# A change to a kernel

A Trainium2 kernel in raw Bass. Each change is traced through the code before it is run; then its result is given, and at the end why.

## The inputs

From the reference program:

~~~python
D_MODEL = 1024
BATCH = 1
SEQ = 512
DEPTH = 1
GRID_W = 64
CTX_LEN = 256
D_FF = 2816
MACARON_WEIGHT = 0.5
S5_WIDTH = 512
S5_GROUP = 16
S5_GROUPS = S5_WIDTH // S5_GROUP
S5_STATE = 64
GLA_HEADS = 4
GLA_DK = 64
GLA_DV = 128
GLA_KEY = GLA_HEADS * GLA_DK
GLA_VAL = GLA_HEADS * GLA_DV
GLA_GATE_RANK = 16
GLA_GATE_NORM = 16.0
GLA_CHUNK = 64
N_DIR = 2
N_BRANCH = 2
N_MOD = 9
RMS_EPS = 1e-6
D_IN = S5_WIDTH + 2 * GLA_KEY + 2 * GLA_VAL + N_DIR * GLA_GATE_RANK + N_BRANCH * D_MODEL
kernel_name = 'hybrid_s5_gla_macaron_dit_layer'
f32 = jnp.float32
~~~

The reference program's inputs, by name, type and shape:

~~~text
x: float32 [1, 512, 1024]
c: float32 [1, 1024]
ctx: float32 [1, 256, 1024]
c_ctx: float32 [1024]
ada_w: float32 [1, 1024, 9216]
ada_b: float32 [1, 9216]
ffn1_norm: float32 [1, 1024]
ffn1_w_gate: float32 [1, 1024, 2816]
ffn1_w_up: float32 [1, 1024, 2816]
ffn1_w_down: float32 [1, 2816, 1024]
mix_norm: float32 [1, 1024]
w_in: float32 [1, 1024, 4128]
s5_lambda_re: float32 [1, 2, 32, 64]
s5_lambda_im: float32 [1, 2, 32, 64]
s5_log_dt: float32 [1, 2, 32]
s5_b_re: float32 [1, 2, 32, 64, 16]
s5_b_im: float32 [1, 2, 32, 64, 16]
s5_c_re: float32 [1, 2, 32, 16, 64]
s5_c_im: float32 [1, 2, 32, 16, 64]
s5_d: float32 [1, 512]
s5_glu_w: float32 [1, 512, 512]
s5_glu_b: float32 [1, 512]
s5_out: float32 [1, 512, 1024]
gla_gate_up: float32 [1, 2, 16, 256]
gla_gate_b: float32 [1, 2, 256]
gla_norm: float32 [1, 512]
gla_out: float32 [1, 512, 1024]
w_o: float32 [1, 1024, 1024]
ffn2_norm: float32 [1, 1024]
ffn2_w_gate: float32 [1, 1024, 2816]
ffn2_w_up: float32 [1, 1024, 2816]
ffn2_w_down: float32 [1, 2816, 1024]
final_norm: float32 [1024]
~~~

## The kernel

This version passes the check below. Parts that the changes do not touch are left out, as marked.

~~~python
from contextlib import ExitStack
import math
import numpy as np
import concourse.bass as bass
from concourse import mybir
F32 = mybir.dt.float32
F32R = mybir.dt.float32r
I32 = mybir.dt.int32
ALU = mybir.AluOpType
ACT = mybir.ActivationFunctionType
AX = mybir.AxisListType
P = 128
D = 1024
KD = D // P
FF = 2816
NL, NC = 512, 256
NT = NL + NC
EPS = 1e-6
G, GC, SP5 = 32, 16, 64
W5 = G * GC
NDIR = 2
DG = NDIR * G
# ... lines 23 to 34 left out
SEG = 4
# ... lines 36 to 41 left out
    def __init__(self, jobs, tiles, side, late=False):
        self.jobs, self.step = jobs, 2 if side else 1
# ... lines 44 to 55 left out
        self.reps, self.tiles, self.side, self.segs, self.units, self.jobs = reps, tiles, side, segs, units, jobs
# ... lines 57 to 61 left out
def _parts(spec):
    parts, segs, units, jobs = [], 0, 0, 0
    for reps, tiles, side, late in spec:
        p = Part(reps, tiles, side, late, segs, units, jobs)
        parts.append(p)
        segs, units, jobs = segs + reps, units + reps * p.useg, jobs + reps * p.jseg
# ... lines 68 to 74 left out
LAST_ORDER = [("down", 0, e) for e in range(KD)] + [("down", 1, e) for e in range(LAST_AHEAD)] + [("sum", 0, 0)] +\
    [("down", 1, e) for e in range(LAST_AHEAD, KD)] + [("sum", 1, 0)]
# ... lines 77 to 83 stand in the diff
RAW_BLOCK = {"p1": (0, 0), "p4": (1, 1), "p2": (0, 1)}
SUMS = ("p7", "p5", "p6", "p3")
SUMS_FOR = {"p7": 1, "p6": 4, "p5": 4, "p3": 4}
BY_DVE = ("p6", "p5")
LEAD = 5
CTX_LAG = 2
# ... lines 90 to 97 stand in the diff
    return 2 if g < ADA_BOTH else 1
def ada_added(g, k):
# ... lines 100 to 103 left out
def fold_width(g):
    return D if ada_vecs(g) == 2 else D // 2
def folds_made(g):
    return FOLDS * (g - ADA_START)
# ... lines 108 to 119 stand in the diff
        table[name] = n
        n += count
    table["end"] = n
_number(UNIT, [("ffn1", FFN_UNITS - 2), ("q0", 1), ("q1", 1), ("glr", 1), ("k", 2), ("v", 4), ("u", 4), ("r", 4),
# ... lines 124 to 129 left out
GLA_JOBS = sum(count for _, _, count in GLA_ORDER)
Y_JOBS = 4
Y_BUFFERS = 6
MERGE_ORDER = [("y", 0), ("y", 1), ("mb", 0), ("y", 2), ("mb", 1), ("mb", 2), ("y", 3), ("mb", 3), ("yt", 0), ("mb", 4), ("yt", 1),
# ... lines 134 to 140 stand in the diff
              ("end", 0)])
NADA = 9 * KD
# ... lines 143 to 194 left out
    for _ in range(_count):
# ... lines 196 to 203 left out
    for name, count, jobs in (("k", 2, JOB["k"]), ("q0", 1, JOB["q0"]), ("glr", 1, JOB["glr"]), ("q1", 1, JOB["q1"]), ("v", 4, JOB["v"]),
                              ("ga", 8, JOB["ga"]), ("wo", 4, JOB["wo"])):
# ... lines 206 to 223 left out
        return Seg(JOB["ffn1"] + tail.jobs, tail.tiles, tail.side, tail.late).gu(2 + v)
# ... lines 225 to 233 left out
def build(nc, a, out):
# ... lines 235 to 242 left out
    def place(name, shape, dt, at=None):
        size = int(np.prod(shape[1:])) * 4
        off = top[0] if at is None else at
        t = nc.alloc_sbuf_tensor_at(name, shape, dt, offset=off)
        if at is None:
            top[0] += (size + 63) // 64 * 64
        assert off + size <= nc.sbuf_usable_end, (name, off + size)
        return t
    KB = 1024
    w_raw = place("w_raw", [P, SLOTS, 1024], F32)
    w_hi_at = top[0]
    w_hi = place("w_hi", [P, SLOTS, 1024], F32R)
    w_lo_at = top[0]
    w_lo = place("w_lo", [P, SLOTS, 1024], F32R)
    h_at = top[0]
    h_hi = place("h_hi", [P, KD, NT], F32R)
    h_lo = place("h_lo", [P, KD, NT], F32R)
    x_at = top[0]
    x = place("x", [P, KD, NT], F32)
    ident = place("ident", [P, P], F32)
    ones = place("ones", [P, P], F32)
    vt = place("vt", [P, P], F32)
    mod = place("mod", [P, NADA, 2], F32)
    amul = place("amul", [P, 3, KD, 2], F32)
    cs = place("cs", [P, KD, 2], F32)
    fold_ones = place("fold_ones", [P, FOLD_BLOCKS], F32)
    eps = place("eps", [P, 1], F32)
# ... lines 270 to 273 left out
    gn_in = place("gn_in", [4, P], F32)
    gn = place("gn", [P, 4], F32)
    dg5 = place("dg5", [P, G // 4], F32)
    strip_eye = place("strip_eye", [P, GC], F32)
    root = place("root", [P, NT // P], F32)
    decay = place("decay", [P, 2, 12], F32)
    oms = place("oms", [P, 16], F32)
    scratch_at = top[0]
# ... lines 282 to 289 left out
    s5_at = top[0] - 2 * NT * 4
    ada_at = (nc.sbuf_usable_end - 4 * (ADA_RING + 2) * D) // 64 * 64
    ada_w = place("ada_w", [P, ADA_RING, D], F32, at=ada_at)
    ada_acc = place("ada_acc", [P, 2, D], F32, at=ada_at + 4 * ADA_RING * D)
    vecs = place("vecs", [P, P], F32, at=ada_at + 4 * ADA_RING * D)
# ... lines 295 to 352 left out
    mb = place("mb", [P, KD, NL], F32, at=h_at + 16 * KB)
    yb_hi = place("yb_hi", [P, 4, NL], F32R, at=h_at + 32 * KB)
    yb_lo = place("yb_lo", [P, 4, NL], F32R, at=h_at + 40 * KB)
    gate_a = place("gate_a", [P, KD, NL], F32, at=scratch_at)
# ... lines 357 to 375 stand in the diff
        s5p[0] += (int(np.prod(shape[1:])) * 4 + 63) // 64 * 64
        assert s5p[0] <= ada_at, name
        return t
    bm = prep("bm", [P, NDIR, 8, GC])
# ... lines 380 to 390 left out
    cms = prep("cms", [P, NDIR, 8, GC])
    s5t_at = s5p[0]
    bp = prep("bp", [P, 4, CH, GC])
    cp = prep("cp", [P, 2, 4, 9, GC])
# ... lines 395 to 400 stand in the diff
    st_at = s5_at + 2 * NT * 4
    tx_hi = place("tx_hi", [P, 2, HK, HT], F32R, at=st_at)
    tx_lo = place("tx_lo", [P, 2, HK, HT], F32R, at=st_at + 8 * KB)
    part_sb = place("part_sb", [P, 2, 3, HT], F32, at=st_at + 16 * KB)
# ... lines 405 to 420 left out
    ps = nc.alloc_psum_tensor("ps", [P, 8, 512], F32)
    def lat(j):
        return ps[:, 2 * (j % 4), :]
    def ctx_(j):
        return ps[:, 2 * (j % 4) + 1, :]
# ... lines 426 to 436 left out
    def odd_bank(n, b):
        return ps[:, 4 * n + 1 + 2 * b, :].rearrange("p (k c) -> p k c", c=HT)
    def two(t, b):
        return t[:, 2 * b:2 * b + 2, :]
    def lam_p(c):
# ... lines 442 to 447 stand in the diff
        return part.late and f == part.tiles - 1
    def both(j, n):
        return ps[:, 2 * (j % 4):2 * (j % 4) + 2, 0:n]
# ... lines 451 to 486 left out
    with ExitStack() as es:
        def sem(name):
            return es.enter_context(nc.semaphore(name))
        job_done = sem("job_done")
        slot_read = [sem(f"slot_read{s}") for s in range(4)]
        w_here = [sem(f"w_here{s}") for s in range(4)]
        w_split = sem("w_split")
# ... lines 494 to 502 stand in the diff
        consts = sem("consts")
        small_in = sem("small_in")
        vec_in = sem("vec_in")
# ... lines 506 to 508 left out
        s5_in_used = sem("s5_in_used")
        x_here = [sem(f"x_here{t}") for t in range(6)]
# ... lines 511 to 517 stand in the diff
        act_hi_ok = sem("act_hi_ok")
# ... lines 519 to 546 left out
        xn_ok = sem("xn_ok")
        h_hi_ok = sem("h_hi_ok")
        h_ok = sem("h_ok")
        dve_own = sem("dve_own")
# ... lines 551 to 611 left out
        def wait_read(eng, j):
            if j >= 4:
                eng.wait_ge(slot_read[j % 4], j // 4)
        def was_read(eng, j):
            eng.wait_ge(slot_read[j % 4], j // 4 + 1)
        def is_done(eng, j):
            eng.wait_ge(job_done, j + 1)
# ... lines 619 to 637 left out
        def ada_src(g, k):
            return a["ada_w"][0][P * k:P * k + P, g * D:g * D + D]
# ... lines 640 to 643 left out
        def _(sp):
            def unit(n, src, view):
                s = n % 4 if isinstance(n, int) else None
                sp.wait_ge(w_split, n + 1)
                sp.dma_start(view, src).then_inc(w_here[s], 16)
            def raw(s, k, c):
                return w_raw[:, s, 0:k * c].rearrange("p (k c) -> p k c", k=k)
            def ada_tile(g, k, first=False):
# ... lines 652 to 654 left out
                sp.dma_start(ada_w[:, s, :], ada_src(g, k)).then_inc(ada_here[s], 16)
            for t in range(4):
# ... lines 657 to 669 stand in the diff
                for d in range(NDIR):
                    for q, name in enumerate(("s5_b_re", "s5_b_im")):
# ... lines 672 to 677 left out
            def ffn(first, pre, parts, with_ada):
# ... lines 679 to 681 left out
                def seg(part, i):
# ... lines 683 to 685 left out
                    f0 = part.segs * SEG
# ... lines 687 to 699 stand in the diff
                            for k in ((0,), (1,), (), (), (), (), (), (2, 3, 4))[v]:
                                ada_tile(ADA_MIX + 1, k)
                    for v in range(part.downs):
                        if part.segs + i == 0:
# ... lines 704 to 708 left out
                        sp.dma_start(raw(s, tiles, c), wd_src[:, bass.ds(i * SEG + f0, tiles), c * v:c * v + c])\
                            .then_inc(w_here[s], 16)
# ... lines 711 to 823 left out
            for st, (kind, nth) in enumerate(STAGES):
                for v in range(2):
# ... lines 826 to 830 left out
                    else:
                        k0 = SEG + 2 * nth
# ... lines 833 to 840 left out
        def _(pool):
# ... lines 842 to 859 left out
            def split_low_rank(n):
                s, c = n % 4, KD * 2 * RANK
                pool.wait_ge(w_here[s], 16 * (n // 4 + 1))
# ... lines 863 to 869 left out
                pool.tensor_tensor(side[:, 0, :, :], src, hi.bitcast(F32), ALU.subtract).then_inc(w_split, 1)
            def ffn(units, jobs, parts_, fresh):
                def seg(part, i):
                    js = Seg(jobs + part.jobs, part.tiles, part.side)
# ... lines 874 to 884 stand in the diff
                            pool.wait_ge(job_done, i * part.jseg + (user + 1))
# ... lines 886 to 891 left out
            while n < UNIT["ffn2"]:
                if n == UNIT["k"]:
                    pool.wait_ge(h_ok, KD + 3)
# ... lines 895 to 925 left out
        def _(pe):
# ... lines 927 to 942 left out
            def wv(s, k, c):
# ... lines 944 to 983 stand in the diff
                pe.wait_ge(root_inv, 1)
# ... lines 985 to 1010 stand in the diff
                if v % 2 == 0:
# ... lines 1012 to 1068 left out
            def spread(o, tiles, made):
# ... lines 1070 to 1085 left out
            def first_jobs(units, jobs):
# ... lines 1087 to 1095 left out
                for h, c in enumerate(HALF):
# ... lines 1097 to 1110 left out
                    if h == 0:
                        half_spread(1)
                        pe.wait_ge(w_split, units + 7)
                        wait_read(pe, jobs + 2)
# ... lines 1115 to 1117 left out
            def ffn(units, jobs, parts, n, norms, act_base):
                two = n == NT
                def seg(part, i):
                    tiles = part.tiles
                    u0 = units + part.units
                    un = i * part.useg + u0
# ... lines 1124 to 1130 stand in the diff
                        for r, st in enumerate((wl, wh)):
                            for q in range(2):
                                pe.matmul((lat, ctx_)[q](js.gu(v))[:, 0:384], st[:, k, :],
                                          h_hi[:, k, 384 * q:384 * q + 384], start=(k == 0 and r == 0), stop=False)
                    def joint_lo(v, k):
                        pe.wait_ge(h_ok, KD * norms + k + 1)
                        wh = wv((u0 + v) % 4, KD, P)[0]
                        for q in range(2):
                            last = pe.matmul((lat, ctx_)[q](js.gu(v))[:, 0:384], wh[:, k, :],
# ... lines 1140 to 1158 stand in the diff
                                first_jobs(un, js.jobs)
# ... lines 1160 to 1678 left out
        def _(act):
            own = [0]
            def link(ins):
                own[0] += 1
                ins.then_inc(act_own, 1)
                act.wait_ge(act_own, own[0])
# ... lines 1685 to 1687 left out
            for name, n in rows:
                src = a[name]
                while len(src.shape) > 1:
# ... lines 1691 to 1733 stand in the diff
                act.activation(s5t[:, 9, :], s5t[:, 6, :], ACT.Sin).then_inc(s5_act, 1)
                link(act.activation(s5t[:, 10, :], s5t[:, 6, :], ACT.Abs))
                act.activation(s5t[:, 11, :], s5t[:, 10, :], ACT.Sin, bias=halfpi[:, :], scale=-1.0).then_inc(s5_act, 1)
            def s5_side(i, f, j):
                act.wait_ge(b_out, i * 64 + 16 * (f + 1))
                if f == 0:
                    cv = ctx_(j).rearrange("p (d q c) -> p d q c", d=NDIR, q=2)
                    for o, q, sg in ((cm, 0, nsgn), (cms, 1, sgn)):
                        act.activation(o[:, :, :, :].rearrange("p d g c -> p d (g c)"), cv[:, :, q, :], ACT.Copy,
                                       scale=sg[:, 0:1])
# ... lines 1744 to 1780 left out
            def ffn(jobs, parts, n, act_base, blocks_of_h=None, tile_hi=None):
                def seg(part, i):
                    js = Seg(jobs + part.jobs, part.tiles, part.side)
                    g = ADA_START + part.segs + i
                    for f in range(part.tiles):
# ... lines 1786 to 1808 left out
                        act.wait_ge(gu_ok, i * SEG + (act_base + part.segs * SEG + f + 1))
                        act.activation(dst, src, ACT.Copy).then_inc(act_hi_ok, 1)
# ... lines 1811 to 1821 left out
                        fold_copies_again(g)
# ... lines 1823 to 1834 stand in the diff
            act.wait_ge(small_in, 16 * SMALL)
            act.activation(s5t[:, 1, :], s5t[:, 0, :], ACT.Exp).then_inc(s5_act, 1)
            ffn(JOB["ffn1"], PARTS1, NT, 0)
# ... lines 1838 to 1845 left out
            act.activation(root[:, 0:4], rows_lat(), ACT.Sqrt, bias=eps[:, :], scale=1.0 / D).then_inc(root_lat, 1)
# ... lines 1847 to 1868 left out
            def evac_tokens(j, dst, n, rows, scale=1.0):
                is_done(act, j)
                ins = act.activation(w_major(dst[:, 0:NL]), row_major(lat(j)[0:rows, :]), ACT.Copy, scale=scale)
                if n == NT:
                    ins = act.activation(dst[:, NL:NT], ctx_(j)[0:rows, 0:NC], ACT.Copy)
# ... lines 1874 to 1889 left out
            def softplus(p):
# ... lines 1891 to 1894 left out
                act.activation(g[:, :].rearrange("p (b c) -> p b c", b=2), both(GJ["z", p], 384), ACT.Abs,
                               bias=vt[:, 124 + 2 * (p % 2) + p // 2:125 + 2 * (p % 2) + p // 2]).then_inc(z_abs, 1)
# ... lines 1897 to 2112 left out
            def group(q):
# ... lines 2114 to 2119 left out
                def quarter(n):
                    t, h, src = quarters_of(q)[n]
                    c = slice(HT * h, HT * h + HT)
                    if q % 2 == 0:
                        if n < 3:
                            act.wait_ge(quarter_ok, 3 * q + n + 1)
                        else:
                            product_done(act, q, 6)
                        if n == 0 and m:
                            act.wait_ge(gated_ok, 4 * m)
                        act.activation(silu[:, t, c], src, ACT.Silu).then_inc(silu_ok, 1)
                    else:
                        act.wait_ge(gated_ok, 4 * m + n + 1)
                        act.activation(act_hi[:, 2 * (m % 2) + t, c], src, ACT.Copy).then_inc(gated_hi, 1)
# ... lines 2134 to 2176 left out
        def _(dve):
            own = [0]
            def link(ins):
                own[0] += 1
                ins.then_inc(dve_own, 1)
                dve.wait_ge(dve_own, own[0])
            TT, TS, STT = dve.tensor_tensor, dve.tensor_scalar, dve.scalar_tensor_tensor
            dve.memset(sgn[0:64, :], -1.0).then_inc(consts, 1)
            dve.memset(sgn[64:128, :], 1.0).then_inc(consts, 1)
            dve.memset(nsgn[0:64, :], 1.0).then_inc(consts, 1)
            dve.memset(nsgn[64:128, :], -1.0).then_inc(consts, 1)
            dve.memset(dg5[:, :], 0.0).then_inc(consts, 1)
            dve.memset(cs_wide[:, :, :], 0.0).then_inc(consts, 1)
            link(dve.memset(fold_ones[:, :], 0.0))
# ... lines 2191 to 2198 stand in the diff
                dve.sem_inc(c_out[q], 16)
# ... lines 2200 to 2212 stand in the diff
                link(TS(f[7], f[5], 1.0 / TWO_PI, ROUND, ALU.mult, ALU.add))
                link(TS(f[7], f[7], -ROUND, None, ALU.add))
                link(STT(f[6], f[7], -PI_1, f[5], ALU.mult, ALU.add))
                link(STT(f[6], f[7], -PI_2, f[6], ALU.mult, ALU.add))
                link(STT(f[6], f[7], -PI_3, f[6], ALU.mult, ALU.add))
                TS(th, f[6], PI_MAX, -PI_MAX, ALU.min, ALU.max).then_inc(s5_dve, 1)
# ... lines 2219 to 2295 left out
            def s5_lags(i, h, j, read):
# ... lines 2297 to 2307 left out
                STT(kf[:, 7, :], strip_eye[:, :], dg5[:, b:b + 1], kf[:, 7, :], ALU.mult, ALU.add).then_inc(k_ok, 1)
            def ada_add(g, k):
                s = k % ADA_RING
                tile = ada_w[:, s, :]
                dve.wait_ge(ada_here[s], (g - ADA_START) * (16 * KD // ADA_RING) + 16 * (k // ADA_RING + 1))
                for v in range(ada_vecs(g)):
                    acc = ada_vec(g, v)
                    if k == 0:
                        TS(acc, tile, cs[:, k, v:v + 1], None, ALU.mult).then_inc(acc_ok, 1)
                    else:
                        dve.wait_ge(acc_ok, ada_added(g, k - 1) + v + 1)
                        STT(acc, tile, cs[:, k, v:v + 1], acc, ALU.mult, ALU.add).then_inc(acc_ok, 1)
# ... lines 2320 to 2331 stand in the diff
                other = ada_vec(g, 1) if ada_vecs(g) == 2 else t[:, w:D]
# ... lines 2333 to 2351 left out
            def scale_cols(q, g_row):
                n = ada_vecs(3 * q + 1)
                STT(amul[:, q, :, 0:n], mod[:, 24 * q + 8:24 * q + 16, 0:n], 1.0,
                    vt[:, g_row:g_row + 8].unsqueeze(2).to_broadcast([P, 8, n]), ALU.add, ALU.mult).then_inc(cols_ok, 1)
# ... lines 2356 to 2370 left out
            def norm(q, n):
# ... lines 2372 to 2374 left out
                def xn(k):
                    if k >= 2:
                        dve.wait_ge(h_ok, KD * q + k - 1)
                    for c, v in parts:
                        ins = STT(gu[:, k % 2, c], x[:, k, c], amul[:, q, k, v:v + 1], rstd(j, c), ALU.mult, ALU.mult)
# ... lines 2380 to 2385 left out
                for k in range(KD):
# ... lines 2387 to 2390 left out
                    for c, v in parts:
                        ins = STT(h_lo[:, k, c], gu[:, k % 2, c], mod[:, 24 * q + k, v:v + 1],
# ... lines 2393 to 2716 left out
            def norm_mixer():
# ... lines 2718 to 2729 left out
                def xn_ctx(k):
                    if k >= 2:
                        dve.wait_ge(hc_ok, k - 1)
                    STT(gu[:, k % 2, c], x[:, k, c], amul[:, 1, k, 1:2], rstd_ctx(), ALU.mult, ALU.mult).then_inc(xnc_ok, 1)
                xn_ctx(0)
                for k in range(KD):
                    if k + 1 < KD:
                        xn_ctx(k + 1)
                    dve.wait_ge(xnc_ok, k + 1)
# ... lines 2739 to 2785 stand in the diff
            s5_angle()
            ffn(JOB["ffn1"], PARTS1, NT, 0, 0)
            norm_mixer()
            def take_logits(p):
# ... lines 2790 to 2794 left out
                dve.sem_inc(slot_read[j % 4], 1)
# ... lines 2796 to 2814 left out
            def masked(p):
# ... lines 2816 to 2820 left out
                for hp in range(2):
                    ins = dve.copy_predicated(at_sb[:, hp, :, :],
# ... lines 2823 to 2952 left out
            dve.tensor_copy(hb[:, :, :], xs[:, NC // CH - 1:NC // CH - 1 + LCH, G:DG][:, ::-1, :]).then_inc(states_ok, 1)
            def yb_low(c):
                dve.wait_ge(ybh_ok, c + 1)
# ... lines 2956 to 2962 stand in the diff
                yb_low(c)
            for t in range(4):
                take_mb(t)
            for c in range(4):
                dve.wait_ge(yh_ok, c + 1)
                TT(y_lo[:, c, :], turned(c), y_hi[:, c, :].bitcast(F32), ALU.subtract).then_inc(yl_ok, 1)
                if c % 2:
                    dve.wait_ge(yl_ok, c + 1)
                    dve.sem_inc(slot_read[MJ["yt", c // 2] % 4], 1)
# ... lines 2972 to 2975 left out
            def ya_low(c):
                j = MJ["glu", c]
                dve.wait_ge(yah_ok, c + 1)
                TT(ya_lo[:, c, :], lat(j), ya_hi[:, c, :].bitcast(F32), ALU.subtract).then_inc(slot_read[j % 4], 1)
# ... lines 2980 to 2988 left out
            def m_low(t):
                dve.wait_ge(mh_ok, t + 1)
                j = JOB["ma"] + t
                TT(m_lo[:, t, :], lat(j), m_hi[:, t, :].bitcast(F32), ALU.subtract).then_inc(m_ok, 1)
                dve.wait_ge(m_ok, t + 1)
# ... lines 2994 to 3000 stand in the diff
                    m_low(t - 1)
# ... lines 3002 to 3107 left out
~~~

## The check

Each version is built for the chip and then run in the instruction-level simulator with its race detector on. The run must end, and the outputs must be finite and agree with the reference within bounds. A version can fail by a data race, a semaphore race, a deadlock, NaN or inf, wrong values, a read of memory that it has not written, or a refusal by the build. The simulator fills memory that was never written with NaN and refuses most reads of bytes that still belong to an earlier tile.

## Change 1, to the kernel above

~~~diff
--- before.py
+++ after.py
@@ -77,7 +77,9 @@
 LAST_BANKS = (4, 6, 2, 0)
 FFN2_JOBS = SEG0_JOBS + KD * (PAIRS - 1) + len(LAST_ORDER)
 HT = NL // 2
-PLAIN = KD // 2
+PLAIN = 5
+QUARTERS = 4
+QW = D // QUARTERS
 HK = KD // 2
 PRODUCTS = ("p1", "p7", "p6", "p4", "p5", "p2", "p3")
 NPROD = len(PRODUCTS)
@@ -90,8 +92,7 @@
 T_ORDER = (0, 1, 3, 2)
 T_BANKS = (1, 1, 1, 0)
 ADA_START = 2
-ADA_RING0, ADA_RING = 6, 2
-ADA_EARLY = 4
+ADA_RING = 2
 ADA_MIX = 7
 ADA_BOTH = 5
 def ada_vecs(g):
@@ -108,12 +109,14 @@
 def is_folded(g):
     return ADA_START < g < ADA_MIX
 STRIP = 32
-JOINT_FROM = 2
+JOINT = 3
 def ada_acc0(g):
     return 1 if g > ADA_MIX else 0
 def ada_summed(nth):
     return ADA_START if nth == 0 else None if nth == 1 else ADA_START + nth - 1
 UNIT, JOB = {}, {}
+def x_job(t):
+    return JOB["x_first"] + t if t < 4 else JOB["x_rest"] + t - 4
 def _number(table, parts):
     n = 0
     for name, count in parts:
@@ -134,7 +137,7 @@
                ("mb", 5), ("mb", 6), ("glu", 0), ("glu", 1), ("glu", 2), ("glu", 3), ("mb", 7)]
 def y_load(h, b):
     return 2 * b + h
-_number(JOB, [("vec", 1), ("x", KD), ("spread", 1), ("row1", 1), ("col1", 1), ("row0", 1), ("col0", 1), ("lam", 1), ("skip", 1),
+_number(JOB, [("x_first", 4), ("vec", 1), ("x_rest", 2), ("skip", 3), ("spread", 1), ("open", 1),
               ("ffn1", FFN1_JOBS), ("norm1", 0), ("q0", 1), ("q1", 1), ("glr", 1), ("k", 2), ("z0", 1), ("z1", 1),
               ("v", 4), ("u0", 1), ("vt", 6), ("gla", GLA_JOBS), ("chunks", 23), ("gb", 6), ("ga", 8), ("merge", len(MERGE_ORDER)),
               ("ma", KD), ("wo", KD), ("ada7", 1), ("wo_b", 4), ("ffn2", FFN2_JOBS),
@@ -357,19 +360,14 @@
     m_hi = place("m_hi", [P, KD, NL], F32R, at=scratch_at)
     m_lo = place("m_lo", [P, KD, NL], F32R, at=v_at + 8 * KB)
     x_in = place("x_in", [P, 6, D], F32, at=h_at)
-    ada_w0 = place("ada_w0", [P, ADA_RING0, D], F32, at=h_at + 24 * KB)
-    ada_hi = place("ada_hi", [P, ADA_EARLY, D], F32, at=w_hi_at)
-    ada_lo = place("ada_lo", [P, ADA_EARLY, D], F32, at=w_lo_at)
-    ada_last = place("ada_last", [P, KD - ADA_RING0, D], F32, at=scratch_at + 24 * KB)
+    quarter_at = ((h_at + 32 * KB, h_at + 40 * KB), (scratch_at + 32 * KB, scratch_at + 24 * KB), (ada_at, scratch_at + 40 * KB))
+    ada_q = [[place(f"ada_q{b}_{g}", [P, KD, QW], F32, at=quarter_at[b][g]) for g in range(2)] for b in range(3)]
     squares = place("squares", [P, 6, D], F32, at=scratch_at)
     scaled = place("scaled", [P, KD, NT], F32, at=scratch_at)
-    ada_row = place("ada_row", [P, 2, D // 4], F32, at=ada_at + 4 * ADA_RING * D)
+    ada_row = place("ada_row", [P, 2, 2 * QW], F32, at=ada_at + 4 * ADA_RING * D)
     cs_wide = place("cs_wide", [P, KD, STRIP], F32, at=ada_at + 4 * ADA_RING * D + 4 * KB)
-    assert scratch_at + 32 * KB <= s5_at
-    def first_tile(g, k):
-        if g:
-            return (ada_hi, ada_lo)[k // ADA_EARLY][:, k % ADA_EARLY, :]
-        return ada_w0[:, k, :] if k < ADA_RING0 else ada_last[:, k - ADA_RING0, :]
+    def quarter_tile(g, q):
+        return ada_q[q if q < 3 else 1][g]
     s5p = [s5_at]
     def prep(name, shape):
         t = place(name, shape, F32, at=s5p[0])
@@ -395,6 +393,7 @@
     ptmp = prep("ptmp", [P, 4, 9, GC])
     bt_sb = prep("bt_sb", [P, 4, P])
     s5t = place("s5t", [P, 16, DG], F32, at=s5t_at)
+    assert scratch_at + 48 * KB <= s5t_at
     lam_in = place("lam_in", [DG, 2, P], F32, at=s5t_at + 4 * KB)
     out_sb = place("out_sb", [P, 4, D], F32, at=h_at)
     xg = place("xg", [P, KD, NL], F32, at=h_at + 16 * KB)
@@ -442,6 +441,12 @@
         return ps[:, 2 * c + 1, :].rearrange("p (k g) -> p k g", g=DG)
     def scan_part(c, shape):
         return ps[:, 5 + 2 * c, 0:int(np.prod(shape))].rearrange("p (k g) -> p k g", g=DG)
+    def lam_cols(q):
+        return ctx_(JOB["open"])[:, P + DG * q:P + DG * q + DG]
+    def gn_cols():
+        return ctx_(JOB["open"])[:, 2 * P:2 * P + 4]
+    def open_cols(q):
+        return ctx_(JOB["open"])[:, 8 * q:8 * q + 8].rearrange("p (g c v) -> p g c v", g=2, c=2)
     def turned(c):
         return (lat, ctx_)[c % 2](MJ["yt", c // 2])
     def by_banks(part, f):
@@ -494,9 +499,12 @@
         hi_made = sem("hi_made")
         ada_here0 = [[sem(f"ada_first{g}_or_gate{g}_{k}") for k in range(KD)] for g in range(2)]
         gate_a_in, gate_b_in = ada_here0
-        GATE_IN = 2 * 16
+        def gate_loaded(t):
+            return 2 * 16 if t < QUARTERS else 16
         ada_here = [sem(f"ada_here{s}") for s in range(ADA_RING)]
+        row_made = sem("row_made")
         row_ok = sem("row_ok")
+        cols_made = sem("cols_made")
         acc_ok = sem("acc_ok")
         fold_copied = sem("fold_copied")
         folded = sem("folded")
@@ -511,7 +519,6 @@
         ms_ok = sem("ms_ok")
         root_ok = sem("root_ok")
         root_inv = sem("root_inv")
-        shift_ok = sem("shift_ok")
         silu_c = sem("silu_c")
         cols_ok = sem("cols_ok")
         gu_ok = sem("gu_ok")
@@ -657,13 +664,22 @@
                 sp.dma_start(x_in[:, t, :], a["x"][0, P * t:P * t + P, :]).then_inc(x_here[t], 16)
             for t in range(2):
                 sp.dma_start(x_in[:, 4 + t, :], a["ctx"][0, P * t:P * t + P, :]).then_inc(x_here[4 + t], 16)
-            for k in range(KD):
-                sp.dma_start(first_tile(1, k), ada_src(1, k)).then_inc(ada_here0[1][k], 16)
             first_src = [a[w][0].rearrange("(k p) c -> p k c", p=P) for w in ("ffn1_w_gate", "ffn1_w_up")]
-            sp.dma_start(raw(0, KD, P), first_src[0][:, :, 0:P]).then_inc(w_here[0], 16)
-            for k in range(KD):
-                sp.dma_start(first_tile(0, k), ada_src(0, k)).then_inc(ada_here0[0][k], 16)
-            sp.dma_start(raw(1, KD, P), first_src[1][:, :, 0:P]).then_inc(w_here[1], 16)
+            def first_unit(v):
+                sp.dma_start(raw(v, KD, P), first_src[v % 2][:, :, P * (v // 2):P * (v // 2) + P]).then_inc(w_here[v], 16)
+            ada_cols_src = a["ada_w"][0].rearrange("(k p) c -> p k c", p=P)
+            def quarter(q):
+                for g in (1, 0):
+                    c = g * D + q * QW
+                    sp.dma_start(quarter_tile(g, q)[:, :, :], ada_cols_src[:, :, c:c + QW]).then_inc(ada_here0[g][q], 16)
+            first_unit(0)
+            quarter(0)
+            first_unit(1)
+            first_unit(2)
+            quarter(1)
+            quarter(2)
+            sp.wait_ge(row_made, 2)
+            quarter(3)
             def s5_batch(i):
                 sp.wait_ge(s5_in_used, i + 1)
                 gs = bass.ds(i * 8, 8)
@@ -687,13 +703,15 @@
                     if part.side:
                         s5_batch(i)
                     for v in range(2 * tiles):
-                        if with_ada and part.segs + i == 0 and v < 2:
+                        if with_ada and part.segs + i == 0 and v < JOINT:
                             continue
                         s = (u0 + v) % 4
                         sp.wait_ge(w_split, n + (v + 1))
                         sp.dma_start(raw(s, KD, P), gu_src[v % 2][:, :, bass.ds(i * (SEG * P) + (f0 + v // 2) * P, P)])\
                             .then_inc(w_here[s], 16)
                         if with_ada and part.segs + i == 0:
+                            if v == 3:
+                                sp.wait_ge(row_made, 3)
                             for k in ((), (), (), (0, 1), (), (2, 3), (4,), (5, 6))[v]:
                                 ada_tile(ADA_START, k, k < ADA_RING)
                         if not with_ada and part.segs + i == 0:
@@ -874,11 +892,7 @@
                     for v in range(part.useg):
                         n = units + part.units + v
                         pool.wait_ge(w_here[n % 4], i * (4 * part.useg) + 16 * (n // 4 + 1))
-                        if fresh and n < 4:
-                            is_done(pool, JOB["row1"])
-                            if n == 2:
-                                pool.wait_ge(h_ok, KD)
-                        else:
+                        if not fresh or n >= 4:
                             user = js.gu(v - 4) if v >= 4 else js.jobs - KD + 2 * v + 1
                             if not fresh and part.segs + i == 0 and v < 4:
                                 user = JOB["wo_b"] + v
@@ -944,40 +958,41 @@
                 return [w[:, s, 0:k * c].rearrange("p (k c) -> p k c", k=k) for w in (w_hi, w_lo)]
             def transpose(o, i):
                 return pe.transpose(o, i, ident[0:i.shape[0], 0:i.shape[0]])
-            pe.wait_ge(consts, 10)
-            pe.wait_ge(vec_in, 16 * 9)
-            transpose(lat(JOB["vec"])[:, 0:P], vecs[:, :]).then_inc(job_done, 1)
-            for k in range(KD):
-                j = JOB["x"] + k
+            def turn_x(t):
+                j = x_job(t)
                 wait_read(pe, j)
-                for t in range(6):
-                    if k == 0:
-                        pe.wait_ge(x_here[t], 16)
-                    last = transpose((lat, ctx_)[t // 3](j)[:, P * (t % 3):P * (t % 3) + P], x_in[:, t, P * k:P * k + P])
+                pe.wait_ge(x_here[t], 16)
+                for k in range(KD):
+                    last = transpose((lat, ctx_)[k // 4](j)[:, P * (k % 4):P * (k % 4) + P], x_in[:, t, P * k:P * k + P])
                 last.then_inc(job_done, 1)
-            def row_products(g, k0=0, k1=KD):
-                j = JOB[f"row{g}"]
-                if k0 == 0:
-                    wait_read(pe, j)
-                for k in range(k0, k1):
-                    pe.wait_ge(ada_here0[g][k], 16)
-                    for q in range(4):
-                        r = STRIP * q
-                        last = pe.matmul(lat(j)[r:r + STRIP, 0:256], cs_wide[:, k, :], first_tile(g, k)[:, 256 * q:256 * q + 256],
-                                         start=(k == 0), stop=(k == KD - 1))
-                    if k == KD - 1:
-                        last.then_inc(job_done, 1)
-                    if g == 0 and k < KD - 1:
-                        keep_busy(2)
+            def turn_vecs():
+                j = JOB["vec"]
+                wait_read(pe, j)
+                pe.wait_ge(vec_in, 16 * 9)
+                transpose(lat(j)[:, 0:P], vecs[:, :]).then_inc(job_done, 1)
             def keep_busy(n):
                 for _ in range(n):
-                    pe.matmul(ctx_(JOB["row0"])[:, 0:P], ident[:, :], ident[:, :], start=True, stop=True)
-            def turn_row(g, jobs):
-                j = JOB[f"col{g}"]
-                wait_read(pe, j)
-                for c in range(2):
-                    last = transpose(lat(j)[:, P * c:P * c + P], ada_row[:, g, P * c:P * c + P])
-                last.then_inc(job_done, jobs)
+                    pe.matmul(ctx_(JOB["open"])[:, 384:512], ident[:, :], ident[:, :], start=True, stop=True)
+            def row_products(q, g):
+                j = JOB["open"]
+                if g and q:
+                    pe.wait_ge(row_ok, q)
+                pe.wait_ge(ada_here0[g][q], 16)
+                for k in range(KD):
+                    r = STRIP * (k % 4)
+                    last = pe.matmul(lat(j)[r:r + STRIP, QW * g:QW * g + QW], cs_wide[:, k, :], quarter_tile(g, q)[:, k, :],
+                                     start=(k < 4), stop=(k >= 4))
+                if g == 0:
+                    last.then_inc(row_made, 1)
+            def turn_rows(q):
+                j = JOB["open"]
+                pe.wait_ge(row_ok, q + 1)
+                for g in range(2):
+                    for c in range(2):
+                        at = 8 * q + 4 * g + 2 * c
+                        last = pe.matmul(ctx_(j)[:, at:at + 2], ada_row[:, q % 2, QW * g + P * c:QW * g + P * c + P], strip_eye[:, 0:2],
+                                         start=True, stop=True)
+                last.then_inc(cols_made, 1)
             def spread_roots():
                 j = JOB["spread"]
                 wait_read(pe, j)
@@ -985,26 +1000,28 @@
                 for t in range(6):
                     o = both(j, 384)[:, t // 3, P * (t % 3):P * (t % 3) + P]
                     last = pe.matmul(o, root[:, t:t + 1].to_broadcast([P, P]), ident[:, :], start=True, stop=True)
-                last.then_inc(job_done, 1)
+                last.then_inc(job_done, 4)
             def turn_lambda():
-                j = JOB["lam"]
+                j = JOB["open"]
                 pe.wait_ge(small_in, 16 * SMALL)
-                wait_read(pe, j)
-                transpose(lat(j)[:, 0:DG], lam_in[:, 0, :])
-                transpose(lat(j)[:, P:P + 4], gn_in[:, :])
-                transpose(lat(j)[:, DG:2 * DG], lam_in[:, 1, :])
+                transpose(lam_cols(0), lam_in[:, 0, :])
+                transpose(gn_cols(), gn_in[:, :])
+                transpose(lam_cols(1), lam_in[:, 1, :]).then_inc(job_done, 1)
+            pe.wait_ge(consts, 11)
+            for t in range(4):
+                turn_x(t)
+            turn_vecs()
+            for t in range(4, 6):
+                turn_x(t)
+            spread_roots()
+            wait_read(pe, JOB["open"])
             pe.wait_ge(silu_c, 1)
-            row_products(1, 0, 4)
-            spread_roots()
-            row_products(1, 4)
-            pe.wait_ge(row_ok, 1)
-            turn_row(1, 1)
-            row_products(0, 0, KD - 1)
-            turn_lambda()
-            row_products(0, KD - 1)
-            pe.wait_ge(row_ok, 2)
-            turn_row(0, 3)
-            keep_busy(5)
+            row_products(0, 1)
+            keep_busy(6)
+            row_products(0, 0)
+            keep_busy(3)
+            turn_rows(0)
+            keep_busy(6)
             def s5_side(i, v, j):
                 h = v // 2
                 pe.wait_ge(bp_ok, i * 8 + (v + 1))
@@ -1124,7 +1141,7 @@
                     js = Seg(jobs + part.jobs, tiles, part.side, part.late)
                     def slot_free(j):
                         pe.wait_ge(slot_read[j % 4], j // 4 + i * (part.jseg // 4))
-                    joint = 2 if two and part.segs + i == 0 else 0
+                    joint = JOINT if two and part.segs + i == 0 else 0
                     def joint_hi(v, k):
                         pe.wait_ge(h_hi_ok, KD * norms + k + 1)
                         wh, wl = wv((u0 + v) % 4, KD, P)
@@ -1140,19 +1157,40 @@
                                              h_lo[:, k, 384 * q:384 * q + 384], start=False, stop=(k == KD - 1))
                         if k == KD - 1:
                             last.then_inc(job_done, 1)
-                    for v in range(joint):
+                    def joint_start(v):
                         pe.wait_ge(w_split, un + (v + 5))
                         slot_free(js.gu(v))
-                        joint_hi(v, 0)
-                        for k in range(JOINT_FROM):
-                            if k + 1 < JOINT_FROM:
-                                joint_hi(v, k + 1)
+                    def joint_step(vs, k):
+                        for v in vs:
+                            joint_hi(v, k)
+                        for v in vs:
                             joint_lo(v, k)
-                    for k in range(JOINT_FROM, KD if joint else 0):
-                        for v in range(joint):
-                            joint_hi(v, k)
-                        for v in range(joint):
-                            joint_lo(v, k)
+                    if joint:
+                        joint_start(0)
+                        joint_start(1)
+                        joint_step((0, 1), 0)
+                        joint_step((0, 1), 1)
+                        row_products(1, 1)
+                        row_products(1, 0)
+                        joint_start(2)
+                        joint_step((2,), 0)
+                        turn_rows(1)
+                        joint_step((2,), 1)
+                        joint_step((0, 1, 2), 2)
+                        row_products(2, 1)
+                        row_products(2, 0)
+                        joint_step((0, 1), 3)
+                        turn_rows(2)
+                        joint_step((2,), 3)
+                        joint_step((0, 1, 2), 4)
+                        row_products(3, 1)
+                        row_products(3, 0)
+                        joint_step((0,), 5)
+                        turn_rows(3)
+                        turn_lambda()
+                        joint_step((1, 2), 5)
+                        joint_step((0, 1, 2), 6)
+                        joint_step((0, 1, 2), 7)
                     for v in range(joint, 2 * tiles):
                         if not two and part.segs + i == 0 and v < 3:
                             if v == 0:
@@ -1691,43 +1729,43 @@
                     src = src.rearrange("a b -> (a b)") if len(src.shape) == 2 else src.rearrange("a b c -> (a b c)")
                 act.dma_start(vecs[r0:r0 + n, :], src.rearrange("(r p) -> r p", p=P)).then_inc(vec_in, 16)
                 r0 += n
-            for q, name in enumerate(("s5_lambda_re", "s5_lambda_im")):
-                for h in range(2):
-                    act.dma_start(lam_in[:, q, SP5 * h:SP5 * h + SP5], a[name][0].rearrange("d g p -> (d g) p"))\
-                        .then_inc(small_in, 16)
-            act.dma_start(s5t[:, 0, :], a["s5_log_dt"][0].rearrange("d g -> (d g)").partition_broadcast(P))\
-                .then_inc(small_in, 16)
-            act.dma_start(gn_in[:, :], a["gla_norm"][0].rearrange("(r p) -> r p", p=P)).then_inc(small_in, 16)
             def row_squares(t):
                 act.wait_ge(x_here[t], 16)
                 act.activation(squares[:, t, :], x_in[:, t, :], ACT.Square, accum_out=root[:, t:t + 1]).then_inc(ms_ok, 1)
-            for t in range(3):
-                row_squares(t)
-            j = JOB["vec"]
-            is_done(act, j)
-            act.activation(vt[:, :], lat(j)[:, 0:P], ACT.Copy).then_inc(slot_read[j % 4], 1)
-            was_read(act, j)
-            act.wait_ge(consts, 10)
-            for v, row in enumerate((104, 112)):
-                act.activation(cs[:, :, v], vt[:, row:row + 8], ACT.Silu)
-                ins = act.activation(cs_wide[:, :, v], vt[:, row:row + 8], ACT.Silu)
-            ins.then_inc(silu_c, 1)
-            for t in range(3, 6):
+            act.wait_ge(consts, 11)
+            act.activation(oms[:, 0:1], eps[:, :], ACT.Sqrt)
+            for t in range(6):
                 row_squares(t)
             act.wait_ge(ms_ok, 6)
             act.activation(root[:, :], root[:, :], ACT.Sqrt, bias=eps[:, :], scale=1.0 / D).then_inc(root_ok, 1)
-            for g in (1, 0):
-                j = JOB[f"row{g}"]
-                is_done(act, j)
-                act.activation(ada_row[:, g, :], lat(j)[:, 0:256], ACT.Copy).then_inc(slot_read[j % 4], 1)
-                was_read(act, j)
-                act.sem_inc(row_ok, 1)
-                if g == 1:
-                    act.wait_ge(cols_ok, 1)
-                    for k in range(PLAIN):
-                        for c, v in ((slice(0, NL), 0), (slice(NL, NT), 1)):
-                            ins = act.activation(scaled[:, k, c], scaled[:, k, c], ACT.Copy, scale=amul[:, 0, k, v:v + 1])
-                        ins.then_inc(xn_ok, 1)
+            j = JOB["vec"]
+            is_done(act, j)
+            act.activation(vt[:, :], lat(j)[:, 0:P], ACT.Copy).then_inc(slot_read[j % 4], 2)
+            was_read(act, j)
+            for v, row in enumerate((104, 112)):
+                ins = act.activation(cs_wide[:, :, v], vt[:, row:row + 8], ACT.Silu)
+            ins.then_inc(silu_c, 1)
+            for v, row in enumerate((104, 112)):
+                ins = act.activation(cs[:, :, v], vt[:, row:row + 8], ACT.Silu)
+            ins.then_inc(silu_c, 1)
+            def small_loads():
+                for q, name in enumerate(("s5_lambda_re", "s5_lambda_im")):
+                    for h in range(2):
+                        act.dma_start(lam_in[:, q, SP5 * h:SP5 * h + SP5], a[name][0].rearrange("d g p -> (d g) p"))\
+                            .then_inc(small_in, 16)
+                act.dma_start(s5t[:, 0, :], a["s5_log_dt"][0].rearrange("d g -> (d g)").partition_broadcast(P))\
+                    .then_inc(small_in, 16)
+                act.dma_start(gn_in[:, :], a["gla_norm"][0].rearrange("(r p) -> r p", p=P)).then_inc(small_in, 16)
+            for q in range(QUARTERS):
+                act.wait_ge(row_made, q + 1)
+                if q >= 2:
+                    act.wait_ge(cols_made, q - 1)
+                act.activation(ada_row[:, q % 2, :], lat(JOB["open"]), ACT.Copy).then_inc(row_ok, 1)
+                for k in (2 * q, 2 * q + 1):
+                    act.wait_ge(xn_ok, k + 1)
+                    act.activation(h_hi[:, k, :], scaled[:, k, :], ACT.Copy).then_inc(h_hi_ok, 1)
+                if q == 0:
+                    small_loads()
             def s5_trig():
                 act.wait_ge(s5_dve, 1)
                 act.activation(s5t[:, 8, :], s5t[:, 4, :], ACT.Exp).then_inc(s5_act, 1)
@@ -1823,12 +1861,6 @@
                 for part in parts:
                     for i in range(part.reps):
                         seg(part, i)
-            act.wait_ge(xn_ok, KD)
-            act.wait_ge(shift_ok, 1)
-            for k in range(KD):
-                for c, v in ((slice(0, NL), 0), (slice(NL, NT), 1)):
-                    ins = act.activation(h_hi[:, k, c], scaled[:, k, c], ACT.Identity, bias=mod[:, k, v:v + 1])
-                ins.then_inc(h_hi_ok, 1)
             for g in range(4):
                 act.dma_start(dg5[STRIP * g:STRIP * g + GC, :], a["s5_d"][0].rearrange("(b g c) -> g c b", g=4, c=GC)[g],
                               allow_slow_non_contiguous=True).then_inc(skip_in, 16)
@@ -2191,8 +2223,8 @@
             for b in range(FOLD_BLOCKS):
                 dve.memset(fold_ones[FOLD_ROWS * b:FOLD_ROWS * b + FOLD_ROWS, b:b + 1], 1.0)
             dve.wait_ge(consts, 10)
-            dve.tensor_reduce(strip_eye[:, :], ident[:, :].rearrange("p (g c) -> p c g", g=4)[:, 0:GC, :], AX.X, ALU.add)
-            dve.sem_inc(s5_in_used, 1)
+            dve.tensor_reduce(strip_eye[:, :], ident[:, :].rearrange("p (g c) -> p c g", g=4)[:, 0:GC, :], AX.X, ALU.add)\
+                .then_inc(consts, 1)
             dve.sem_inc(b_out, 16)
             dve.sem_inc(k_out, 16)
             for q in range(2):
@@ -2200,13 +2232,13 @@
             f = [s5t[:, q, :] for q in range(16)]
             dt, lr, li, th = f[1], f[2], f[3], f[6]
             def s5_lambda():
-                j = JOB["lam"]
+                j = JOB["open"]
                 is_done(dve, j)
-                dve.tensor_copy(li, lat(j)[:, DG:2 * DG])
-                dve.tensor_copy(gn[:, :], lat(j)[:, P:P + 4])
-                TS(lr, lat(j)[:, 0:DG], -1e-4, None, ALU.min).then_inc(slot_read[j % 4], 1)
+                dve.tensor_copy(li, lam_cols(1))
+                dve.tensor_copy(gn[:, :], gn_cols())
+                TS(lr, lam_cols(0), -1e-4, None, ALU.min).then_inc(slot_read[j % 4], 1)
             def s5_angle():
-                was_read(dve, JOB["lam"])
+                was_read(dve, JOB["open"])
                 dve.wait_ge(s5_act, 1)
                 TT(f[4], lr, dt, ALU.mult)
                 link(TT(f[5], li, dt, ALU.mult))
@@ -2320,12 +2352,6 @@
             def ada_bias(cols, g):
                 t, n = slice(KD * g, KD * g + KD), ada_vecs(g)
                 return TT(mod[:, t, 0:n], cols[:, :, 0:n], vt[:, t].unsqueeze(2).to_broadcast([P, KD, n]), ALU.add)
-            def strip_bias(j, g):
-                t = slice(KD * g, KD * g + KD)
-                strips = lat(j)[:, 0:256].rearrange("p (c q r) -> p q c r", c=2, q=4)
-                o = mod[:, t, :].rearrange("p (q c) v -> p q c v", q=4)
-                row = vt[:, t].rearrange("p (q c) -> p q c", q=4).unsqueeze(3).to_broadcast([P, 4, 2, 2])
-                return TT(o, strips[:, :, :, 0:2], row, ALU.add)
             def fold(g):
                 dve.wait_ge(fold_copied, folds_made(g) - 1)
                 t, w = ada_vec(g, 0), fold_width(g)
@@ -2739,47 +2765,53 @@
                     dve.wait_ge(hc_hi_ok, k + 1)
                     STT(h_lo[:, k, c], gu[:, k % 2, c], mod[:, 24 + k, 1:2], h_hi[:, k, c].bitcast(F32),
                         ALU.add, ALU.subtract).then_inc(hc_ok, 1)
-            def scaled_tile(k, j):
-                for b, c, v in ((0, slice(0, 384), 0), (1, slice(384, NL), 0), (1, slice(NL, NT), 1)):
-                    rs = both(j, 384)[:, b, c.start - 384 * b:c.stop - 384 * b]
-                    ins = STT(scaled[:, k, c], x[:, k, c], amul[:, 0, k, v:v + 1], rs, ALU.mult, ALU.mult)
-                ins.then_inc(xn_ok, 1)
             def plain_tile(k, j):
                 by_bank = [t[:, k, :].rearrange("p (b c) -> p b c", b=2) for t in (scaled, x)]
-                TT(by_bank[0], by_bank[1], both(j, 384), ALU.mult)
-            for k in range(KD):
-                j = JOB["x"] + k
+                return TT(by_bank[0], by_bank[1], both(j, 384), ALU.mult)
+            def quarter_mod(q):
+                c = slice(2 * q, 2 * q + 2)
+                dve.wait_ge(cols_made, q + 1)
+                by_group = mod[:, 0:2 * KD, :].rearrange("p (g k) v -> p g k v", g=2)[:, :, c, :]
+                bias = vt[:, 0:2 * KD].rearrange("p (g k) -> p g k", g=2)[:, :, c].unsqueeze(3).to_broadcast([P, 2, 2, 2])
+                link(TT(by_group, open_cols(q), bias, ALU.add))
+                last = STT(amul[:, 0, c, :], mod[:, KD + 2 * q:KD + 2 * q + 2, :], 1.0,
+                           vt[:, 72 + 2 * q:74 + 2 * q].unsqueeze(2).to_broadcast([P, 2, 2]), ALU.add, ALU.mult)
+                if q < QUARTERS - 1:
+                    link(last)
+                else:
+                    last.then_inc(cols_ok, 1)
+                    dve.wait_ge(cols_ok, 1)
+                for k in (2 * q, 2 * q + 1):
+                    for t, v in ((slice(0, NL), 0), (slice(NL, NT), 1)):
+                        last = TS(scaled[:, k, t], scaled[:, k, t], amul[:, 0, k, v:v + 1], mod[:, k, v:v + 1], ALU.mult, ALU.add)
+                    last.then_inc(xn_ok, 1)
+            def quarter_low(q):
+                for k in (2 * q, 2 * q + 1):
+                    dve.wait_ge(h_hi_ok, k + 1)
+                    TT(h_lo[:, k, :], scaled[:, k, :], h_hi[:, k, :].bitcast(F32), ALU.subtract).then_inc(h_ok, 1)
+            for t in range(6):
+                j = x_job(t)
                 is_done(dve, j)
-                dve.tensor_copy(x[:, k, :].rearrange("p (b c) -> p b c", b=2), both(j, 384)).then_inc(slot_read[j % 4], 1)
+                dve.tensor_copy(x[:, :, P * t:P * t + P], ps[:, 2 * (j % 4):2 * (j % 4) + 2, :].rearrange("p b (k c) -> p (b k) c", c=P))\
+                    .then_inc(slot_read[j % 4], 2 if t in (3, 4) else 1)
             dve.wait_ge(root_ok, 1)
             dve.reciprocal(root[:, :], root[:, :]).then_inc(root_inv, 1)
-            for k in range(KD - 4, KD):
-                was_read(dve, JOB["x"] + k)
-            is_done(dve, JOB["spread"])
+            for t in (0, 3, 4, 5):
+                was_read(dve, x_job(t))
+            j = JOB["spread"]
+            is_done(dve, j)
             for k in range(PLAIN):
-                plain_tile(k, JOB["spread"])
-            j = JOB["col1"]
-            is_done(dve, j)
-            link(strip_bias(j, 1))
-            dve.sem_inc(slot_read[j % 4], 1)
-            dve.sem_inc(slot_read[JOB["skip"] % 4], 1)
-            scale_cols(0, 72)
-            dve.wait_ge(cols_ok, 1)
+                plain_tile(k, j)
+            dve.wait_ge(silu_c, 2)
+            quarter_mod(0)
+            quarter_low(0)
             for k in range(PLAIN, KD):
-                scaled_tile(k, JOB["spread"])
-            dve.wait_ge(xn_ok, KD)
-            dve.sem_inc(slot_read[JOB["spread"] % 4], 1)
-            j = JOB["col0"]
-            is_done(dve, j)
-            strip_bias(j, 0).then_inc(shift_ok, 1)
-            dve.wait_ge(shift_ok, 1)
-            dve.sem_inc(slot_read[j % 4], 1)
-            for k in range(KD):
-                dve.wait_ge(h_hi_ok, k + 1)
-                for c, v in ((slice(0, NL), 0), (slice(NL, NT), 1)):
-                    ins = STT(h_lo[:, k, c], scaled[:, k, c], mod[:, k, v:v + 1], h_hi[:, k, c].bitcast(F32),
-                              ALU.add, ALU.subtract)
-                ins.then_inc(h_ok, 1)
+                last = plain_tile(k, j)
+            last.then_inc(slot_read[j % 4], 1)
+            for q in range(1, QUARTERS):
+                quarter_mod(q)
+                quarter_low(q)
+            dve.sem_inc(s5_in_used, 1)
             s5_lambda()
             for k in range(2):
                 ada_add(ADA_START, k)
@@ -2956,7 +2988,7 @@
                 TT(yb_lo[:, c, :], r_sb[:, c, :], yb_hi[:, c, :].bitcast(F32), ALU.subtract).then_inc(yb_ok, 1)
             def take_mb(t):
                 j = MJ["mb", t]
-                dve.wait_ge(gate_b_in[t], GATE_IN)
+                dve.wait_ge(gate_b_in[t], gate_loaded(t))
                 is_done(dve, j)
                 TT(mb[:, t, :], lat(j), gate_b[:, t, :], ALU.mult).then_inc(slot_read[j % 4], 1)
             for c in range(4):
@@ -2994,7 +3026,7 @@
                 dve.sem_inc(slot_read[j % 4], 1)
             for t in range(KD):
                 j = JOB["ma"] + t
-                dve.wait_ge(gate_a_in[t], GATE_IN)
+                dve.wait_ge(gate_a_in[t], gate_loaded(t))
                 is_done(dve, j)
                 TT(lat(j), lat(j), gate_a[:, t, :], ALU.mult).then_inc(gate_a_used, 1)
                 if t:
~~~

### Trace

1. Hunks in order.
- Constants: PLAIN 5, QUARTERS 4, QW 256, one ADA_RING of 2, JOINT 3.
- JOB renumbered; `x_job` added.
- SBUF: `ada_w0/ada_hi/ada_lo/ada_last` removed, `ada_q` (six 8 KiB tiles) added, `ada_row` widened, an assert added.
- PSUM views `lam_cols`, `gn_cols`, `open_cols`, all in `ctx_(JOB["open"])`.
- Semaphores: `row_made` and `cols_made` added, `shift_ok` removed, `gate_loaded` added.
- SP: quarter loads, three first units, two `row_made` waits.
- Pool: the first four units lose their waits.
- PE: new opening and a joint segment of three units.
- ACT: new order, `h_hi` written as a copy.
- DVE: `strip_eye` increments `consts`; `quarter_mod` and `quarter_low` added; `s5_in_used` raised later.

2. Job numbers: x_first 0-3, vec 4, x_rest 5-6, skip 7-9, spread 10, open 11, ffn1 12. `job_done` reaches 4 after four x tiles, 5 after vec, 7 after x5, 11 through `then_inc(job_done, 4)`, and 12 in `turn_lambda`. `is_done` of spread waits for 11, and of open for 12. The first joint increment comes after `turn_lambda`, making 13.

3. `slot_read` totals before ffn1 should each be 3.
- Slot 0: x0 gives 1, vec gives 2.
- Slot 1: x1 gives 1, x4 gives 2.
- Slot 2: x2, x5 and spread give 1 each.
- Slot 3: x3 gives 2, `s5_lambda` gives 1.
All reach 3. Can vec's increment by 2 satisfy DVE's wait for x0? PE's `wait_read` for job 4 needs `slot_read[0]` >= 1 first, so the ACT increment follows DVE's.

4. SBUF overlays. `h_hi` takes h_at+0..24 KiB, over `x_in`; `h_lo` takes 24..48 KiB. `ada_q[0]` lies at 32..48 KiB. `h_lo` k=0,1 ends at 30 KiB; k=2 spans 30..33 KiB and is written in `quarter_low(1)`, after `cols_made` 2, hence after the quarter 0 products. `ada_q[1]` and `ada_q[2][1]` use scratch 24..48 KiB, above `squares` and `scaled` (24 KiB each), and below `s5t_at` by the assert. The s5 input buffers that overlap them are loaded only after the late `s5_in_used`.

5. Reloads. Quarter 3 reuses `ada_q[1]`, and SP waits `row_made` 2, raised by the last g=0 matmul of quarter 1; g=1 came earlier, and matmuls complete in program order. `ada_q[2][0]` is 8 KiB at `ada_at`, exactly the two ring slots; `ada_tile` starts after `row_made` 3. `ada_row` covers `vecs`, but ACT writes it after `row_made` 1, after `turn_vecs`. The later `ada_add` writes over `ada_row` and `cs_wide` follow `is_done(open)`, behind every PE reader.

6. Could SP and PE wait on each other? Units 0, 1, 2 and quarters 0, 1, 2 are queued before SP waits `row_made` 2. PE reaches quarter 1 after joint k=0,1, which need only quarter 0 values. Quarter 2 follows k=2, from quarter 1. Quarter 3 follows k=4, from quarter 2. Unit 3 is not needed by JOINT 3. No cycle appears. Gate counts also fit: the first four semaphores had one quarter load, so 32, and the others 16.

7. Values. Product k goes to strip k%4. `start` on k 0..3 clears its own quadrant, and k 4..7 accumulate. Starting g=0 clears bits in finished g=1 columns but, by the Trainium skill's PSUM page, not their data. `strip_eye[p,c]` is 1 where p%32 equals c, so the matmul with `strip_eye[:, 0:2]` sums the strips. `consts` 11 orders it before PE. `open_cols` order is g, c, v, matching `at = 8*q + 4*g + 2*c`. `h_hi + h_lo` equals x times `amul` plus shift. The x copy from two banks merges b stride 512 with k stride 128, four per bank.

8. DVE dependencies: `mod` then `amul` pass through `link`; at q=3, `cols_ok` serves. `h_lo` waits `h_hi_ok`, which follows `xn_ok`. PARTS1 is left out, so whether the first part has step 1 cannot be seen; the three joint jobs fit slots 0, 1, 2 if it does.

9. PSUM banks. Open is slot 3: `lat` is bank 6, `ctx_` bank 7. Bank 6: ACT copies after `row_made`; PE's next write waits `row_ok` q. Quarter 0's `keep_busy(3)` writes bank 7 then, so bank 6 is clear.

10. Bank 7: who writes while DVE reads `open_cols(0)`? `turn_rows(0)` ends with `last.then_inc(cols_made, 1)`. DVE passes `dve.wait_ge(cols_made, q + 1)` and reads bank 7 in `TT(by_group, open_cols(q), bias, ALU.add)`. PE's next line is `keep_busy(6)`: six matmuls into `ctx_(JOB["open"])[:, 384:512]`, bank 7, all quadrants, with no wait on DVE. Columns 0..7 and 384..511 do not overlap in bytes, but the Trainium skill's PSUM page says a TensorE write and a VectorE read in one bank and quadrant collide whatever the address. Nothing orders the pair. The old `keep_busy` used bank 1 (job 12) while the column results were in bank 2 (job 13), so this sharing is new.

11. The later bank 7 writes. `turn_rows(1)` follows a joint step needing `h_ok` 1, after DVE's read of quarter 0. `turn_rows(2)` follows k=3, after quarter 1's read; `turn_rows(3)` follows k=5, after quarter 2's. But `turn_lambda` follows `turn_rows(3)` at once, waiting only for `small_in`, and transposes into bank 7 columns 128..259 while DVE may read columns 24..31. That is a second unordered pair.

12. Weighing: counts, reuse, values and the visible waits hold. The faults are the bank 7 pairs; the `keep_busy(6)` one comes first, and no semaphore separates its two sides. The forecast is a PSUM bank conflict between PE and DVE. The remaining doubt is whether disjoint columns in one bank are reported by the detector; if not, the rest looks sound.

Verdict before the run: it fails with a data race (chance of passing: 46 in 100).

### Result

The version failed with a data race.

~~~text
PsumBankConflict: PSUM bank conflict (core 0): DVE READ(ps) and the earlier PE WRITE(ps) both use PSUM bank 7, partitions 0-31, and nothing orders them: the earlier instruction is PE instruction #90 and engine DVE is only synchronized with PE instructions through #84.
Prior Instruction I-1867 :  PE Matmult out=[dt.float32@ps_set+3968:[[4096, 128], [1, 128]]] in=[dt.float32@ident_55_set:[[128, 128], [1, 128]], dt.float32@ident_55_set:[[128, 128], [1, 128]]] start_tensor_calc=True stop_tensor_calc=True tile_size=(128, 128) tile_position=(0, 0) 
Current Instruction I-12812 : DVE TensorTensor wait:S[cols_made]>=1 out=[dt.float32@mod_58_set:[[144, 128], [16, 2], [1, 4]]] in=[dt.float32@ps_set+3584:[[4096, 128], [1, 8]], dt.float32@vt_57_set:[[128, 128], [8, 2], [1, 2], [0, 2]]] op=AluOpType.add  update:S[dve_own]++1
~~~

## Trying a fix

Step 10 found this: PE #90 is the last of six `keep_busy(6)` matmuls (offset 3968, bank 7 column 384); `cols_made` covers only #84, `turn_rows(0)`'s last. Bank 1 is free for them. Step 11's `turn_lambda` pair is mended too, by moving the call behind `h_ok` 7.

~~~diff
--- before.py
+++ after.py
@@ -973,5 +973,5 @@
             def keep_busy(n):
                 for _ in range(n):
-                    pe.matmul(ctx_(JOB["open"])[:, 384:512], ident[:, :], ident[:, :], start=True, stop=True)
+                    pe.matmul(ctx_(JOB["vec"])[:, 384:512], ident[:, :], ident[:, :], start=True, stop=True)
             def row_products(q, g):
                 j = JOB["open"]
@@ -1188,7 +1188,7 @@
                         joint_step((0,), 5)
                         turn_rows(3)
-                        turn_lambda()
                         joint_step((1, 2), 5)
                         joint_step((0, 1, 2), 6)
+                        turn_lambda()
                         joint_step((0, 1, 2), 7)
                     for v in range(joint, 2 * tiles):
~~~

Bank 1 was last read for x0, before PE's `wait_read` of job 4, and joint job 12 follows in PE order. `h_ok` 7 comes after DVE's read of `open_cols(3)`, and `turn_lambda` still raises `job_done` to 12 before the k=7 increments. No wait or count is added, and `quarter_low(3)` needs no lambda. The remaining risk is a second fault in left-out lines, hidden so far; a pass is likely. Chance of passing: 80 in 100.

The patched version passed the check.

The run confirms the two moves together; neither was tested alone, and the patched version was not run on a chip. No message named the `turn_lambda` pair, which rests on the code. The patch cures the fault: no engine reads bank 1 then, and `h_ok` at 7 orders the last `open_cols` read. It gives up only the earlier place of `turn_lambda` among the joint steps.

## Why change 1 failed

The deciding rule is in the Trainium skill's PSUM page: two engines on one bank and quadrant must be ordered, even at disjoint columns. Before the change `turn_lambda` had its own job and a `wait_read`.

A chip would be harmed when the two overlap in time: the page measured a TensorE write against a VectorE read raising `PSUM_COLLISION`, with colliding readers mostly getting wrong data.

The trace in hindsight. The forecast was right, and step 10 decided it, naming the pair, the bank and the missing wait. The result settles step 12's doubt: the detector does report disjoint columns of one bank. Step 11's second pair is real by the code, but no run reported it; the patched version orders it through `h_ok`. Step 10's recount of the old kernel holds: row0 was job 12, bank 1, and col0 job 13, bank 2. Step 8 left PARTS1 open because its lines are not printed; the pass of the patched version supports the slot use it assumed. Step 7 leaves a factor out of its sentence on `h_hi + h_lo`: `plain_tile` first multiplies `x` by the spread reciprocal root, and `quarter_mod` then scales that product by `amul` and adds the shift.

To carry over. When a change gathers several small PSUM results and dummy matmuls into one bank, list every TensorE write into that bank issued after the increment that releases another engine's read, and require for each that it is ordered after that read, or goes to another bank or to other quadrants, even where the columns are disjoint.
